# A change to a kernel

A Trainium2 kernel in Tile for eight cores. Each change is traced through the code before it is run; then its result is given, and at the end why.

## The inputs

From the reference program:

~~~python
D_MODEL = 1024
BATCH = 1
SEQ = 1024
DEPTH = 1
CHUNK = 64
A_HEADS = 8
A_KV_HEADS = 2
A_HEAD_DIM = 64
A_GROUP = A_HEADS // A_KV_HEADS
A_WINDOW = 128
A_WIN_CHUNKS = A_WINDOW // CHUNK
A_KEYS = A_WIN_CHUNKS * CHUNK
B_HEADS = 4
B_HEAD_DIM = 128
CONV_WIDTH = 4
PEER_HEADS = 8
N_KEYS = 128
N_EXPERTS = N_KEYS * N_KEYS
PEER_QUERY_DIM = 256
PEER_TOPK = 16
PEER_TOKEN_BLOCK = 128
LN_EPS = 1e-5
NORM_EPS = 1e-6
DN_ALPHA = (2 * DEPTH) ** 0.25
DN_BETA = (8 * DEPTH) ** -0.25
A_Q_W = A_HEADS * A_HEAD_DIM
A_KV_W = A_KV_HEADS * A_HEAD_DIM
B_W = B_HEADS * B_HEAD_DIM
MIX_WIDTH = A_Q_W + B_W
IN_WIDTHS = (A_Q_W, A_KV_W, A_KV_W, 3 * B_W, B_W, B_HEADS, B_HEADS)
IN_PROJ_W = sum(IN_WIDTHS)
IN_SPLITS = tuple(int(s) for s in np.cumsum(IN_WIDTHS)[:-1])
kernel_name = 'hybrid_swa_gdn_peer_deepnorm'
~~~

The reference program's inputs, by name, type and shape, before any split over the cores:

~~~text
x: bfloat16 [1, 1024, 1024]
ln_in_g: bfloat16 [1024]
ln_in_b: bfloat16 [1024]
w_in: bfloat16 [1, 1024, 2824]
conv_w: bfloat16 [1, 4, 1536]
a_sinks: bfloat16 [1, 8]
b_a_log: bfloat16 [1, 4]
b_dt_bias: bfloat16 [1, 4]
b_norm_w: bfloat16 [1, 128]
w_out: bfloat16 [1, 1024, 1024]
ln1_g: bfloat16 [1, 1024]
ln1_b: bfloat16 [1, 1024]
w_query: bfloat16 [1, 1024, 2048]
sub_keys: bfloat16 [1, 8, 2, 128, 128]
expert_u: bfloat16 [1, 16384, 1024]
expert_v: bfloat16 [1, 16384, 1024]
ln2_g: bfloat16 [1, 1024]
ln2_b: bfloat16 [1, 1024]
~~~

## The kernel

This version passes the check below. Parts that the changes do not touch are left out, as marked.

~~~python
import numpy as np
import ml_dtypes
import concourse.bass as bass
import concourse.tile as tile
from concourse import mybir
BF = mybir.dt.bfloat16
F16 = mybir.dt.float16
F32 = mybir.dt.float32
I32 = mybir.dt.int32
ACT = mybir.ActivationFunctionType
OP = mybir.AluOpType
AX = mybir.AxisListType
GROUPS = [list(range(8))]
ALPHA = 2.0 ** 0.25
LN_EPS = 1e-5
NORM_EPS = 1e-6
PAIRS = [(a, 16 // (a + 1)) for a in range(8)]
NCAND = sum(n for _, n in PAIRS) + 8
LEVELS = 6
def input_shard_spec():
    eight = ("core_a", "core_b", "hbm")
    return {"expert_u": (None, eight, None), "expert_v": (None, eight, None)}
def _tables():
# ... lines 24 to 64 left out
    mrow[0] = -30000.0
    idt = np.eye(128).astype(np.float16)
    idb = np.concatenate([np.eye(128), np.broadcast_to(np.repeat(np.arange(128), 2)[None, :], (128, 256))], axis=1).astype(ml_dtypes.bfloat16)
    return idt, idb, cb, off, cf, foff, ci, flag, mrow
def kernel(tc, ins, outs):
    nc = tc.nc
    V, S, G, T, D = nc.vector, nc.scalar, nc.gpsimd, nc.tensor, nc.sync
# ... lines 72 to 89 left out
    keep = tc.alloc_tile_pool(name="keep", bufs=1)
    ps = tc.alloc_tile_pool(name="ps", bufs=6, space=bass.MemoryType.PSUM)
    def pst(name, dt=F32, tag="p", n=512):
        return ps.tile([128, n if dt == F32 else 2 * n], dt, name=name, tag=tag, bufs={"p": 5, "q": 2, "w": 1}[tag])
    def fl(ap):
        return ap.rearrange("p a b -> p (a b)")
    uT = keep.tile([128, 16, 8, 128], BF, name="uT")
    hAll = keep.tile([128, 8, 8, 128], F16, name="hAll")
    wb = keep.tile([128, 8, 2056], BF, name="wb", tag="b1")
    wat = keep.tile([128, 8, 768], BF, name="wat", tag="b2")
    hT1 = keep.tile([128, 8, 128], F16, name="hT1")
    sel4 = keep.tile([128, 896], F16, name="sel4")
    idt = sel4[:, 384:512]
    idb = keep.tile([128, 384], BF, name="idb")
    identb = idb[:, 0:128]
    iota2 = idb[:, 128:384]
    mhalf = keep.tile([128, 16], F32, name="mhalf")
    one1 = keep.tile([128, 1], F32, name="one1")
    g2b = keep.tile([128, 2, 256], BF, name="g2b")
    epsl = keep.tile([128, 1], F32, name="epsl")
    G.memset(epsl[:], LN_EPS / ALPHA ** 2)
    skT = keep.tile([128, 16, 128], BF, name="skT")
    cf = keep.tile([128, cf_np.shape[1]], F32, name="cf")
    ci = keep.tile([128, 128], I32, name="ci")
    colv = keep.tile([128, 80], F32, name="colv")
    wt0 = keep.tile([128, 512], F16, name="wt0")
    V.memset(wt0[:], 0.5)
    G.memset(sel4[:], 0.0)
    G.memset(mhalf[:], -0.5)
    G.memset(one1[:], 1.0)
    eps6 = keep.tile([128, 1], F32, name="eps6")
    G.memset(eps6[:], NORM_EPS)
    w1 = tc.alloc_tile_pool(name="w1", bufs=1)
    wa = tc.alloc_tile_pool(name="wa", bufs=1)
    xo = wa.tile([128, 1024], BF, name="xo")
    xh = wa.tile([64, 1024], BF, name="xh")
    vecs = wa.tile([128, 128], BF, name="vecs")
# ... lines 127 to 136 left out
    flag = w1.tile([128, 1], F32, name="flag")
    mrow = w1.tile([128, 1], F32, name="mrow")
    msk = w1.tile([128, 8], F32, name="msk")
    D.dma_start(out=flag[:], in_=flag_d[bass.ds(pid, 1), :, :].rearrange("o p f -> (o p) f"))
    def wload(t, c0, c1, base):
        D.dma_start(out=t[:, :, c0 - base:c1 - base], in_=w_in[:, c0:c1].rearrange("(k p) c -> p k c", p=128))
    wload(wb, 1280, 1792, 768)
    wload(wb, 2816, 2824, 768)
    small = w1.tile([128, 16], BF, name="small")
    D.dma_start(out=small[:, 8:12], in_=ins["b_a_log"][0:1, :].to_broadcast([128, 4]))
    D.dma_start(out=small[:, 12:16], in_=ins["b_dt_bias"][0:1, :].to_broadcast([128, 4]))
    D.dma_start(out=cf[:], in_=cf_d[:, :])
    cb = w1.tile([128, cb_np.shape[1]], F16, name="cb")
# ... lines 150 to 152 left out
    wload(wat, 0, 768, 0)
    D.dma_start(out=small[:, 0:8], in_=ins["a_sinks"][0:1, :].to_broadcast([128, 8]))
    D.dma_start(out=mrow[:], in_=mrow_d[bass.ds(pid, 1), :, :].rearrange("o p f -> (o p) f"))
    wload(wb, 2304, 2816, 768)
    D.dma_start(out=cb[:, off["bias"]:], in_=cb_d[:, off["bias"]:])
    D.dma_start(out=msk[:], in_=msk_d[bass.ds(pid, 1), :, :].rearrange("o p f -> (o p) f"))
    nw = w1.tile([128, 128], BF, name="nw")
    D.dma_start(out=nw[:], in_=ins["b_norm_w"][0:1, :].to_broadcast([128, 128]))
    wo = w1.tile([128, 8, 1024], BF, name="wo")
    skn = w1.tile([128, 16, 128], BF, name="skn")
    D.dma_start(out=ci[:], in_=ci_d[:, :])
    D.dma_start(out=skn[:], in_=sk[:, :, :, :].rearrange("h p n c -> n (h p) c"))
    def uload(a, b):
        D.dma_start(out=uT[:, a:b, :, :].rearrange("p e k c -> p e (k c)"), in_=eu[128 * a:128 * b, :].rearrange("(e p) d -> p e d", p=128))
# ... lines 167 to 169 left out
    def C(k, a=0, n=128):
        return cb[:, off[k] + a:off[k] + a + n]
    def CF(k, a=0, n=128):
        return cf[:, foff[k] + a:foff[k] + a + n]
    def b4(ap, n=4):
        return ap.unsqueeze(1).to_broadcast([128, n, 128])
    def rsq(out, in_, eps, scale=1.0):
        n, m = out.shape[0], out.shape[1]
        V.tensor_scalar(out, in_, scale, eps, OP.mult, OP.add)
        V.reciprocal(out, out)
        S.activation(out, out, ACT.Sqrt)
    def stats(srcs, n, nm, pool, eps):
        st = pool.tile([n, len(srcs), 6], F32, name="st" + nm)
        mv = pool.tile([n, 2], F32, name="mv" + nm)
        rs = pool.tile([n, 1], F32, name="rs" + nm)
        nb = pool.tile([n, 1], F32, name="nb" + nm)
        for i in range(len(srcs)):
            V.bn_stats(st[:, i, :], srcs[i])
        V.bn_aggr(mv[:], fl(st[:]))
        rsq(rs[:], mv[:, 1:2], eps)
        V.scalar_tensor_tensor(nb[:], mv[:, 0:1], -1.0, rs[:], OP.mult, OP.mult)
        return mv, rs, nb
    ET = mybir.EngineType
    order = tc.manual_schedule(engines={ET.PE, ET.Activation, ET.DVE})
    order.__enter__()
    cp = (V.tensor_copy, S.copy)
    pwarm = pst("pwarm", tag="w")
    def warm(n):
        for _ in range(n):
            T.matmul(pwarm[:], wt0[:, 0:128], wt0[:], start=True, stop=True)
    def warms(n):
        for _ in range(n):
            T.matmul(pwarm[:, 0:128], wt0[:, 0:128], wt0[:, 0:128], start=True, stop=True)
    S.preload_act_table_set("sqrt_and_others")
    warm(8)
    xno = wa.tile([128, 1024], F16, name="xno")
    xnh = wa.tile([64, 1024], F16, name="xnh")
# ... lines 207 to 209 left out
    jk = wa.tile([64, 1024], BF, name="jk")
    sto = w1.tile([128, 2, 6], F32, name="sto")
    mvo = w1.tile([128, 2], F32, name="mvo")
    rso = w1.tile([128, 1], F32, name="rso")
    mvh = w1.tile([64, 4], F32, name="mvh")
# ... lines 215 to 223 left out
    dg = wa.tile([128, 12, 4, 128], BF, name="dg")
    BLK = [4, 5, 6, 7, 8, 9, 10, 11, 0, 1, 2, 3]
    def mkdg(b, eng):
        sc = colv[:, 32 + b:80:12].unsqueeze(2).to_broadcast([128, 4, 128])
        eng.tensor_tensor(dg[:, b, :, :], b4(identb), sc, OP.mult)
    S.preload_act_table_set("natural_log_exp_and_others")
    V.tensor_scalar(xno[:], xo[:], mvo[:, 0:1], rso[:], OP.subtract, OP.mult)
    V.tensor_scalar(xnh[:], xh[:], mvh[:, 1:2], mvh[:, 3:4], OP.add, OP.mult)
    hT = w1.tile([128, 8, 192], F16, name="hT")
    warm(2)
    for ks in (range(0, 5), range(5, 8)):
        ph = pst("ph", F16)
        b0_ = ks[0]
        for k in ks:
            T.transpose(ph[:, 192 * (k - b0_) + 64:192 * (k - b0_) + 192], xno[:, 128 * k:128 * (k + 1)], idt)
        for k in ks:
            T.transpose(ph[:, 192 * (k - b0_):192 * (k - b0_) + 64], xnh[:, 128 * k:128 * (k + 1)], sel4[0:64, 384:448])
        for k in ks:
            src = ph[:, 192 * (k - b0_):192 * (k - b0_) + 192]
            if k < 5:
                V.tensor_scalar(hT[:, k, :], src, colv[:, k:k + 1], colv[:, 8 + k:9 + k], OP.mult, OP.add)
            else:
                S.activation(hT[:, k, :], src, ACT.Identity, bias=colv[:, 8 + k:9 + k], scale=colv[:, k:k + 1])
# ... lines 247 to 250 left out
    xc = wa.tile([128, 12, 131], F16, name="xc")
    pcs = {}
    def chan(n, eng=None):
        if n % 2 == 0:
            pcs[n // 2] = pst("pc")
        pc = pcs[n // 2]
        b = n % 2
        c0 = 128 * BLK[n]
        for k in range(8):
            T.matmul(pc[:, 131 * b:131 * (b + 1)], wb[:, k, c0:c0 + 128], hT[:, k, 61:192], start=k == 0, stop=k == 7)
        if eng:
            eng(fl(xc[:, n - 1:n + 1, :]), pc[:, 0:262])
    qkv = w1.tile([128, 12, 128], F16, name="qkv")
    zs = w1.tile([128, 512], F16, name="zs")
    def conv(g, half=None):
        if half != 1:
            pcs["cv"] = pst("pcv")
        pcv = pcs["cv"]
        for b in range(4):
            if half is not None and b // 2 != half:
                continue
            s = 4 * g + b
            for tp in range(4):
                T.matmul(pcv[:, 128 * b:128 * (b + 1)], xc[:, s, tp:tp + 128], dg[:, BLK[s], tp, :], start=tp == 0, stop=tp == 3)
        if half != 0:
            S.activation(fl(qkv[:, BLK[4 * g]:BLK[4 * g] + 4, :]), pcv[:], ACT.Silu)
    eg = w1.tile([128, 16], F32, name="eg")
    decT = w1.tile([128, 4, 128], F16, name="decT")
    ab = w1.tile([128, 8], F32, name="ab")
    gt = w1.tile([128, 8, 4], F32, name="gt")
    eal = w1.tile([128, 4], F32, name="eal")
    beta = w1.tile([128, 4], F32, name="beta")
    nbeta = w1.tile([128, 4], F32, name="nbeta")
    gu = wa.tile([128, 4, 128], F32, name="gu")
    gg = gt[:, 4, :]
    sq = wa.tile([128, 8, 128], F16, name="sq")
    ssq = w1.tile([128, 8], F32, name="ssq")
    rq = w1.tile([128, 8], F32, name="rq")
    fac = w1.tile([128, 24], F32, name="fac")
    qk = w1.tile([128, 4, 4, 128], F16, name="qk", tag="t4")
    wk = w1.tile([128, 4, 2, 128], F16, name="wk")
    kd = w1.tile([128, 4, 128], F16, name="kd")
    qkT = w1.tile([128, 4, 4, 128], F16, name="qkT")
    dgl = w1.tile([128, 2, 4, 128], F16, name="dgl")
    qa = w1.tile([128, 8, 128], F16, name="qa")
    G.memset(qa[:], 0.0)
    mT = w1.tile([128, 4, 128], F16, name="mT")
    inT = w1.tile([128, 4, 128], F16, name="inT")
    cnT = w1.tile([128, LEVELS, 4, 128], F16, name="cnT", tag="t8")
    dT = w1.tile([128, 4, 128], F16, name="dTl")
    dn = w1.tile([128, 4, 128], F16, name="dnl")
    ka = w1.tile([128, 192], F16, name="ka")
    va0 = w1.tile([128, 128], F16, name="va0")
    kk = w1.tile([128, 2, 192], F16, name="kk")
    va1 = w1.tile([64, 128], F16, name="va1")
    def l2s(o):
        V.tensor_tensor(sq[:, o:o + 4, :], qkv[:, o:o + 4, :], qkv[:, o:o + 4, :], OP.mult)
    def l2(o):
        V.tensor_reduce(ssq[:, o:o + 4], sq[:, o:o + 4, :], AX.X, OP.add)
        if o:
            S.activation(rq[:, o:o + 4], ssq[:, o:o + 4], ACT.Ln, bias=eps6[:])
            S.activation(rq[:, o:o + 4], rq[:, o:o + 4], ACT.Exp, scale=-0.5)
        else:
            V.tensor_scalar(rq[:, o:o + 4], ssq[:, o:o + 4], NORM_EPS, None, OP.add)
            G.tensor_tensor(rq[:, o:o + 4], rq[:, o:o + 4], mhalf[:, 0:4], OP.pow)
    def scl(dst, o, f):
        V.tensor_tensor(dst, qkv[:, o:o + 4, :], f.unsqueeze(2).to_broadcast([128, 4, 128]), OP.mult)
    def tr4(n, eng):
        pt = pst("pt", F16)
        for h in range(4):
            T.transpose(pt[:, 128 * h:128 * (h + 1)], qk[:, n, h, :], idt)
        eng(fl(qkT[:, n, :, :]), pt[:, 0:512])
    S.activation(eal[:], small[:, 8:12], ACT.Exp)
    pab = pst("pab")
    for k in range(8):
        T.matmul(pab[:, 0:8], hT[:, k, 64:192], wb[:, k, 2048:2056], start=k == 0, stop=k == 7)
    chan(0)
    V.tensor_copy(ab[:], pab[:, 0:8])
    V.tensor_tensor(gt[:, 0, :], ab[:, 0:4], small[:, 12:16], OP.add)
    V.tensor_scalar(gt[:, 1, :], gt[:, 0, :], -1.0, None, OP.mult)
    V.tensor_tensor(gt[:, 1, :], gt[:, 1, :], gt[:, 0, :], OP.max)
    S.activation(gt[:, 5, :], ab[:, 4:8], ACT.Exp, scale=-1.0)
    S.activation(gt[:, 2, :], gt[:, 1, :], ACT.Exp, scale=-1.0)
    S.activation(gt[:, 2, :], gt[:, 2, :], ACT.Ln, bias=one1[:])
    S.preload_act_table_set("silu_and_others")
    chan(1, V.tensor_copy)
    chan(2)
    chan(3, V.tensor_copy)
    V.scalar_tensor_tensor(gt[:, 3, :], gt[:, 0, :], 0.0, gt[:, 2, :], OP.max, OP.add)
    V.scalar_tensor_tensor(gt[:, 4, :], gt[:, 3, :], -1.0, eal[:], OP.mult, OP.mult)
    for h in range(4):
        V.tensor_scalar(gu[:, h, :], CF("up"), gg[:, h:h + 1], None, OP.mult)
    conv(0)
    pg = pst("pg")
    T.matmul(pg[:, 0:4], CF("tri"), gg, start=True, stop=True)
    T.matmul(pg[:, 4:8], CF("up"), gg, start=True, stop=True)
    T.matmul(pg[:, 8:12], CF("cm", 0), gg, start=True, stop=True)
    T.matmul(pg[:, 12:16], CF("cm", 128), gg, start=True, stop=True)
    pd = pst("pd")
    for h in range(4):
        T.matmul(pd[:, 128 * h:128 * (h + 1)], gu[:, h, :], CF("tri"), start=True, stop=True)
    S.preload_act_table_set("natural_log_exp_and_others")
    l2s(4)
    l2(4)
    V.tensor_scalar(gt[:, 5, :], gt[:, 5, :], 1.0, None, OP.add)
    V.reciprocal(beta[:], gt[:, 5, :])
    V.tensor_scalar(nbeta[:], beta[:], -1.0, None, OP.mult)
    V.tensor_scalar(gt[:, 6, :], beta[:], 2.0, None, OP.mult)
    scl(qk[:, 2, :, :], 4, rq[:, 4:8])
    V.tensor_tensor(mT[:], b4(idt), gt[:, 6, :].unsqueeze(2).to_broadcast([128, 4, 128]), OP.mult)
    S.activation(eg[:], pg[:, 0:16], ACT.Exp)
    S.activation(fl(decT[:]), pd[:], ACT.Exp)
    chan(4)
    tr4(2, S.copy)
    pbb = pst("pbb")
    T.matmul(pbb[:], wt0[:, 0:128], fl(mT[:]), start=True, stop=True)
    chan(5, S.copy)
    V.tensor_tensor(qk[:, 3, :, :], pbb[:].rearrange("p (a b) -> p a b", a=4), decT[:], OP.mult)
    V.tensor_tensor(cnT[:, 0, :, :], qk[:, 3, :, :], b4(C("lv", 0)), OP.mult)
    pkk = pst("pkk")
    for h in range(4):
        T.matmul(pkk[:, 128 * h:128 * (h + 1)], qkT[:, 2, h, :], qkT[:, 2, h, :], start=True, stop=True)
    pk4 = pkk[:].rearrange("p (a b) -> p a b", a=4)
    V.tensor_tensor(dT[:], pk4, cnT[:, 0, :, :], OP.mult)
    V.tensor_tensor(dT[:], dT[:], b4(idt), OP.add)
    V.tensor_tensor(mT[:], pk4, qk[:, 3, :, :], OP.mult)
    chan(6)
    chan(7, S.copy)
    pt = pst("ptd", F16)
    for h in range(4):
        T.transpose(pt[:, 128 * h:128 * (h + 1)], dT[:, h, :], idt)
    V.tensor_copy(fl(dn[:]), pt[:, 0:512])
    V.tensor_tensor(cnT[:, 1, :, :], mT[:], b4(C("lv", 128)), OP.mult)
    V.tensor_tensor(fac[:, 12:16], rq[:, 4:8], beta[:], OP.mult)
    V.tensor_tensor(fac[:, 16:20], fac[:, 12:16], eg[:, 0:4], OP.mult)
    V.scalar_tensor_tensor(fac[:, 20:24], rq[:, 4:8], -1.0, eg[:, 4:8], OP.mult, OP.mult)
    S.preload_act_table_set("silu_and_others")
    chan(8)
    conv(1)
    G.tensor_tensor(kd[:], qkv[:, 4:8, :], fac[:, 20:24].unsqueeze(2).to_broadcast([128, 4, 128]), OP.mult)
    for c in range(2):
        G.tensor_tensor(dgl[:, c, :, :], b4(idt), eg[:, 8 + 4 * c:12 + 4 * c].unsqueeze(2).to_broadcast([128, 4, 128]), OP.mult)
    bia = C("bias", 0, 1536).rearrange("p (h e) -> p h e", h=8)
    G.tensor_scalar(bia[:, :, 0:64], bia[:, :, 0:64], mrow[:], None, OP.add)
    def f_qa(js):
        def f():
            if js[0] == 0:
                pcs["qa"] = pst("pq", tag="q")
            pq = pcs["qa"]
            for j in js:
                for k in range(8):
                    T.matmul(pq[:, 128 * j:128 * (j + 1)], wat[:, k, 128 * j:128 * (j + 1)], hT[:, k, 64:192], start=k == 0, stop=k == 7)
            if js[-1] == 3:
                S.activation(qa[0:64, 0:8:2, :], pq[0:64, :].rearrange("p (a b) -> p a b", a=4), ACT.Copy, scale=0.125)
                S.activation(qa[64:128, 1:8:2, :], pq[64:128, :].rearrange("p (a b) -> p a b", a=4), ACT.Copy, scale=0.125)
        return f
    def f_ka():
        pk = pst("pk", tag="q")
        for k in range(8):
            T.matmul(pk[:, 0:192], wat[:, k, 512:640], hT[:, k, :], start=k == 0, stop=k == 7)
        V.tensor_copy(ka[:], pk[:, 0:192])
    def f_va():
        pcs["va"] = pst("pva", tag="q")
        for k in range(8):
            T.matmul(pcs["va"][:, 0:128], hT[:, k, 0:128], wat[:, k, 640:768], start=k == 0, stop=k == 7)
        V.tensor_copy(va0[:], pcs["va"][:, 0:128])
    def f_vb():
        pvb = pst("pvb", tag="q")
        for k in range(8):
            T.matmul(pvb[0:64, 0:128], hT[:, k, 128:192], wat[:, k, 640:768], start=k == 0, stop=k == 7)
        V.tensor_copy(va1[:], pvb[0:64, 0:128])
    def f_z(n):
        if n == 0:
            pcs["z"] = pst("pz", tag="q")
        for k in range(4 * n, 4 * n + 4):
            T.matmul(pcs["z"][:], hT[:, k, 64:192], wb[:, k, 1536:2048], start=k == 0, stop=k == 7)
        if n:
            pass
    def f_wv(h0):
        for h in (h0, h0 + 1):
            S.activation(wk[:, h, 0, :], qkv[:, 8 + h, :], ACT.Copy, scale=nbeta[:, h:h + 1])
    def f_kbe():
        scl(wk[:, :, 1, :], 4, fac[:, 16:20])
    def f_q0():
        G.tensor_scalar(fac[:, 0:4], rq[:, 0:4], 128.0 ** -0.5, None, OP.mult)
        G.tensor_tensor(fac[:, 4:8], fac[:, 0:4], eg[:, 0:4], OP.mult)
        for n in range(2):
            G.tensor_tensor(qk[:, n, :, :], qkv[:, 0:4, :], fac[:, 4 * n:4 * n + 4].unsqueeze(2).to_broadcast([128, 4, 128]), OP.mult)
        G.tensor_tensor(inT[:], decT[:], b4(C("triT")), OP.mult)
    def f_cn(l):
        return lambda: V.tensor_tensor(cnT[:, l, :, :], mT[:], b4(C("lv", 128 * l)), OP.mult)
    fills = [[f_cn(2), lambda: chan(9, V.tensor_copy)], [f_cn(3), lambda: chan(10), lambda: chan(11, S.copy)],
             [lambda: conv(2, 0), f_cn(4)], [lambda: conv(2, 1), f_kbe],
             [f_qa((0,)), lambda: l2s(0), lambda: f_wv(0)], [f_qa((1,)), lambda: l2(0), lambda: f_wv(2)],
             [f_qa((2,)), f_cn(5), f_q0], [f_qa((3,))],
             [f_ka], [f_va]]
    cur = [(dT[:, 2 * g:2 * g + 2, :], dn[:, 2 * g:2 * g + 2, :]) for g in range(2)]
    for l in range(1, LEVELS):
        ys = []
        for g in range(2):
            py = pst("py")
            for h in range(2):
                T.matmul(py[:, 128 * h:128 * (h + 1)], cnT[:, l, 2 * g + h, :], cur[g][1][:, h, :], start=True, stop=g == 0)
                if g:
                    T.matmul(py[:, 128 * h:128 * (h + 1)], idt, idt, start=False, stop=True)
            y = w1.tile([128, 2, 128], F16, name="y%d%d" % (g, l % 2))
            if g:
                S.copy(fl(y[:]), py[:, 0:256])
            else:
                V.tensor_tensor(y[:], py[:, 0:256].rearrange("p (a b) -> p a b", a=2), b4(idt, 2), OP.add)
            ys.append(y)
        for f in fills[2 * l - 2]:
            f()
        new = []
        for g in range(2):
            last = l == LEVELS - 1
            pn = pst("pn")
            for h in range(2):
                T.matmul(pn[:, 128 * h:128 * (h + 1)], ys[g][:, h, :], cur[g][0][:, h, :], start=True, stop=True)
                if not last:
                    T.matmul(pn[:, 256 + 128 * h:256 + 128 * (h + 1)], cur[g][0][:, h, :], ys[g][:, h, :], start=True, stop=True)
            nx = w1.tile([128, 2, 2, 128], F16, name="nx%d%d" % (g, l % 2))
            w = 256 if last else 512
            cp[g](nx[:].rearrange("p a b c -> p (a b c)")[:, 0:w], pn[:, 0:w])
            new.append((nx[:, 0, :, :], nx[:, 1, :, :]))
        cur = new
        for f in fills[2 * l - 1]:
            f()
    def f_kk():
        pk2 = pst("pk2", tag="q")
        for n in range(2):
            T.matmul(pk2[:, 192 * n:192 * (n + 1)], C("dup", 128 * n), ka[:], start=True, stop=True)
        S.copy(fl(kk[:]), pk2[:, 0:384])
    def DT(h):
        return cur[h // 2][0][:, h % 2, :]
    wa.release()
    wm = tc.alloc_tile_pool(name="wm", bufs=1, reuse_waits="tile")
    wkc = wm.tile([128, 4, 2, 128], F16, name="wkc")
    for hh in range(2):
        pw = pst("pw")
        for h in range(2):
            T.matmul(pw[:, 256 * h:256 * (h + 1)], DT(2 * hh + h), fl(wk[:, 2 * hh + h, :, :]), start=True, stop=True)
        cp[hh](wkc[:, 2 * hh:2 * hh + 2, :, :].rearrange("p a b c -> p (a b c)"), pw[:])
    aT = wm.tile([128, 2, 4, 128], F16, name="aT")
    a0 = wm.tile([128, 4, 128], F16, name="a0")
    b0 = wm.tile([128, 4, 128], F16, name="b0")
    def op_d(c):
        pa = pst("pa")
        T.matmul(pa[:], idt, fl(dgl[:, c, :, :]), start=True, stop=False, skip_group_check=True)
        return pa
    def op_a(c, l_, r_, dst, eng, pa=None):
        pa = pa or op_d(c)
        for h in range(4):
            T.matmul(pa[:, 128 * h:128 * (h + 1)], l_(h), r_(h), start=False, stop=True, skip_group_check=True)
        eng(dst, pa[:])
    r0, r1 = slice(0, 64), slice(64, 128)
    pa1 = op_d(1)
    f_vb()
    op_a(1, lambda h: wkc[r1, h, 1, :], lambda h: kd[r1, h, :], fl(aT[:, 1, :, :]), V.tensor_copy, pa1)
    pb = pst("pb")
    for h in range(4):
        T.matmul(pb[:, 128 * h:128 * (h + 1)], kd[r0, h, :], wkc[r0, h, 0, :], start=True, stop=True)
    S.copy(fl(b0[:]), pb[:])
    op_a(0, lambda h: kd[r0, h, :], lambda h: wkc[r0, h, 1, :], fl(a0[:]), V.tensor_copy)
    pbt = pst("pbt", tag="q")
    for h in range(4):
        T.matmul(pbt[:, 128 * h:128 * (h + 1)], kd[r1, h, :], wkc[r1, h, 0, :], start=h == 0, stop=False, skip_group_check=True)
    f_kk()
    atb = wm.tile([128, 1024], F16, name="atb", tag="ab2")
    for h in range(4):
        T.matmul(pbt[:, 128 * h:128 * (h + 1)], aT[:, 1, h, :], b0[:, h, :], start=False, stop=True, skip_group_check=True)
    S.copy(atb[:, 512:1024], pbt[:])
    for g in range(2):
        pat = pst("pat")
        for h in (2 * g, 2 * g + 1):
            T.matmul(pat[:, 128 * (h % 2):128 * (h % 2) + 128], a0[:, h, :], aT[:, 1, h, :], start=True, stop=True)
        cp[g](atb[:, 256 * g:256 * (g + 1)], pat[:, 0:256])
    S.preload_act_table_set("exp_and_others")
    sAll = hAll[:].rearrange("p r k t -> p r (k t)")
    with tc.collective(replica_groups=GROUPS, shared_outs=[sAll], sems=1) as cc:
        inc = cc.remote_dma_broadcast_einops(sAll, atb[:], remote_sem=cc.sems[0], repeat="R p f -> S p R f")
        cc.wait_inc(cc.sems[0], inc, acquire=[sAll])
    wqs = keep.tile([128, 8, 2048], BF, name="wqs", tag="b1")
    G.tensor_copy(wqs[:, :, 0:1], sAll[:, :, 0:1])
    for k in range(8):
        D.dma_start(out=wqs[:, k, :], in_=wq[128 * k:128 * (k + 1), :])
    nws = wm.tile([128, 128], F16, name="nws")
    zw = wm.tile([128, 4, 128], F16, name="zw")
    mx = wm.tile([128, 8], F32, name="mx")
    nmx = wm.tile([128, 8], F32, name="nmx")
    esk = wm.tile([128, 8], F32, name="esk")
    den = wm.tile([128, 8], F32, name="den")
    prT = wm.tile([128, 8, 128], F16, name="prT", tag="a2")
    prT2 = wm.tile([64, 8, 128], F16, name="prT2")
    yt = wm.tile([128, 1024], F16, name="yt")
    yT = wm.tile([128, 8, 128], F16, name="yT")
    mid = wm.tile([128, 8, 128], F16, name="mid")
    G.tensor_tensor(mid[:, 4:8, :], b4(idt), msk[:, 4:8].unsqueeze(2).to_broadcast([128, 4, 128]), OP.mult)
    G.tensor_tensor(mid[:, 1:4, :], b4(idt, 3), msk[:, 1:4].unsqueeze(2).to_broadcast([128, 3, 128]), OP.mult)
    zc = wm.tile([128, 512], F16, name="zc")
    def f_u(e, eng=None):
        for m in range(2):
            pt = pst("pu", BF)
            for k in range(4):
                T.transpose(pt[:, 128 * k:128 * (k + 1)], uT[:, e, 4 * m + k, :], identb)
            (eng or cp[m])(fl(uT[:, e, 4 * m:4 * m + 4, :]), pt[:, 0:512])
    def f_ue(e, m, eng):
        pt = pst("pu", BF)
        for k in range(4):
            T.transpose(pt[:, 128 * k:128 * (k + 1)], uT[:, e, 4 * m + k, :], identb)
        return lambda: eng(fl(uT[:, e, 4 * m:4 * m + 4, :]), pt[:, 0:512])
    def f_uh(e, m, eng):
        f_ue(e, m, eng)()
    tr4(1, S.copy)
    for g2 in range(4):
        p_ = pst("psc")
        h0 = 4 * (g2 // 2) + g2 % 2
        T.matmul(p_[:, 0:384], idt, bia[:, h0:h0 + 3:2, :], start=True, stop=False, skip_group_check=True)
        for u in range(2):
            h = h0 + 2 * u
            T.matmul(p_[:, 192 * u:192 * (u + 1)], qa[:, h, :], kk[:, h // 4, :], start=False, stop=True, skip_group_check=True)
        hs = slice(h0, h0 + 3, 2)
        V.tensor_reduce(mx[:, hs], p_[:, 0:384].rearrange("p (u e) -> p u e", u=2), AX.X, OP.max)
        V.tensor_tensor(mx[:, hs], mx[:, hs], small[:, hs], OP.max)
        V.tensor_scalar(nmx[:, hs], mx[:, hs], -1.0, None, OP.mult)
        if g2 == 0:
            pr = w1.tile([128, 8, 192], F16, name="pr", tag="t8")
        for u in range(2):
            h = h0 + 2 * u
            S.activation(pr[:, h, :], p_[:, 192 * u:192 * u + 192], ACT.Exp, bias=nmx[:, h:h + 1], accum_out=den[:, h:h + 1])
    V.tensor_tensor(esk[:], small[:, 0:8], nmx[:], OP.add)
    S.activation(esk[:], esk[:], ACT.Exp)
    f_z(0)
    f_z(1)
    kcT = wm.tile([128, 4, 128], F16, name="kcT")
    pkc = pst("pkc", tag="q")
    for h in range(4):
        T.matmul(pkc[:, 128 * h:128 * (h + 1)], wk[:, h, 1, :], DT(h), start=True, stop=True)
    V.tensor_copy(fl(kcT[:]), pkc[:])
    tr4(0, V.tensor_copy)
    pa0 = op_d(0)
    S.activation(zs[:], pcs["z"][:], ACT.Tanh, scale=0.5)
    op_a(0, lambda h: wkc[r0, h, 1, :], lambda h: kd[r0, h, :], fl(aT[:, 0, :, :]), S.copy, pa0)
    V.tensor_tensor(den[:], den[:], esk[:], OP.add)
    V.tensor_scalar(den[:], den[:], ALPHA, None, OP.mult)
    S.preload_act_table_set("sqrt_and_others")
    pm = []
    def pm_gen():
        for n in range(2):
            p_ = pst("pm", tag="q")
            pm.append(p_)
            T.matmul(p_[:], idt, hres[:, 512 * n:512 * (n + 1)], start=True, stop=False)
            yield
        for n in range(2):
            for k in range(4):
                T.matmul(pm[n][:], yT[:, k, :], wo[:, k, 512 * n:512 * (n + 1)], start=False, stop=False)
                yield
    pmg = pm_gen()
    def pmf(n):
        for _ in range(n):
            next(pmg, None)
    pt = pst("ptp", F16)
    for h in (0, 2, 1, 3, 4, 6, 5, 7):
        T.transpose(pt[:, 128 * h:128 * (h + 1)], pr[:, h, 0:128], idt)
    V.tensor_copy(fl(prT[:]), pt[:])
    V.scalar_tensor_tensor(zs[:], zs[:], 1.0, pcs["z"][:], OP.add, OP.mult)
    pt = pst("ptp2", F16)
    for h in range(8):
        T.transpose(pt[0:64, 128 * h:128 * (h + 1)], pr[:, h, 128:192], idt)
    V.tensor_copy(fl(prT2[:]), pt[0:64, :])
    pqk = pst("pqk")
    for h in range(4):
        T.matmul(pqk[:, 128 * h:128 * (h + 1)], qkT[:, 2, h, :], qkT[:, 0, h, :], start=True, stop=True)
    hres = wm.tile([128, 1024], F16, name="hres", tag="a2")
    def f_res():
        pt = pst("pres", F16)
        for k in range(8):
            T.transpose(pt[:, 128 * k:128 * (k + 1)], hT[:, k, 64:192], idt)
        return lambda: V.tensor_copy(hres[:], pt[:])
    def f_pya():
        pya = pst("pya")
        for h in range(8):
            kv = h // 4
            T.matmul(pya[:, 64 * h:64 * h + 64], prT[:, h, :], va0[:, 64 * kv:64 * kv + 64], start=h == 0, stop=False, skip_group_check=True)
        for h in range(8):
            kv = h // 4
            T.matmul(pya[:, 64 * h:64 * h + 64], prT2[:, h, :], va1[:, 64 * kv:64 * kv + 64], start=False, stop=True, skip_group_check=True)
        return lambda: V.tensor_tensor(yt[:, 0:512].rearrange("p (h d) -> p h d", h=8), pya[:].rearrange("p (h d) -> p h d", h=8),
                                       den[:].unsqueeze(2).to_broadcast([128, 8, 64]), OP.mult)
    st = wm.tile([128, 3, 512], F16, name="sstate")
    a5 = wm.tile([128, 4, 128], F16, name="a5n")
    a4 = wm.tile([128, 4, 128], F16, name="a4n")
    yc = wm.tile([128, 512], F16, name="yc")
    cc_ = wm.tile([128, 512], F16, name="ccomp")
    def X(r, a=0, n=512):
        return sAll[:, r, a:a + n]
    def B(r, a=0, n=512):
        return sAll[:, r, 512 + a:512 + a + n]
    def stR(r):
        return B(0) if r == 1 else st[:, r - 2, :]
    pY, pC = pst("pY", tag="q"), pst("pC", tag="q")
    pS = {}
    def mm(out, l_, r_, start=False, stop=False):
        T.matmul(out, l_, r_, start=start, stop=stop, skip_group_check=True)
    def heads(out, l_, r_, hs=range(4), stop=True, o=0, start=False):
        for h in hs:
            c = slice(128 * h, 128 * (h + 1))
            mm(out[:, 128 * h - o:128 * (h + 1) - o], l_[:, c], r_[:, c], stop=stop, start=start and h == hs[0])
    def pair(nm, add):
        p_ = [pst(nm), pst(nm)]
        mm(p_[1][:, 0:256], idt, add(1), start=True)
        return p_
    def evict(dst, p_, add):
        V.tensor_tensor(dst[:, 0:256], p_[0][:, 0:256], add(0), OP.add)
        S.copy(dst[:, 256:512], p_[1][:, 0:256])
    def addB(r):
        return lambda g: B(r, 256 * g, 256)
    def scanB(r):
        pS[r] = pair("pS", addB(r))
    def scan(r):
        for g in range(2):
            heads(pS[r][g], X(r), stR(r), (2 * g, 2 * g + 1), o=256 * g, start=g == 0)
        evict(stR(r + 1), pS[r], addB(r))
    def toSel(f):
        for g in range(2):
            f(g, psel[g])
    def pick(r, src, start=False):
        toSel(lambda g, p_: mm(p_[:, 0:256], mid[:, r, :], src[:, 256 * g:256 * (g + 1)], start=start))
    def apply(l_, r_):
        toSel(lambda g, p_: heads(p_, l_, r_, (2 * g, 2 * g + 1), o=256 * g))
    mm(pY[:], mid[:, 5, :], b4(idt), start=True)
    mm(pC[:], mid[:, 4, :], b4(idt), start=True)
    scanB(1)
    scan(1)
    V.scalar_tensor_tensor(zc[:].rearrange("p (a b) -> p a b", a=4), X(6).rearrange("p (a b) -> p a b", a=4), msk[:, 7:8], b4(mid[:, 6, :]), OP.mult, OP.add)
    pA5, pA4 = pst("pA5", F16), pst("pA4", F16)
    for h in range(4):
        T.transpose(pA5[:, 128 * h:128 * (h + 1)], X(5, 128 * h, 128), idt)
    S.copy(fl(a5[:]), pA5[:, 0:512])
    for h in range(4):
        T.transpose(pA4[:, 128 * h:128 * (h + 1)], X(4, 128 * h, 128), idt)
    scanB(2)
    scan(2)
    V.tensor_copy(fl(a4[:]), pA4[:, 0:512])
    heads(pY, fl(a5[:]), zc)
    S.copy(yc[:], pY[:])
    psel = [pst("psel", tag="w"), pst("psel")]
    pick(1, B(0), start=True)
# ... lines 699 to 701 left out
    heads(pC, fl(a4[:]), yc)
    S.copy(cc_[:], pC[:])
    V.reciprocal(den[:], den[:])
    V.tensor_tensor(inT[:], pqk[:].rearrange("p (a b) -> p a b", a=4), inT[:], OP.mult)
    apply(yc, B(4))
# ... lines 707 to 709 left out
    G.tensor_scalar(nws[:], nw[:], 0.5 / ALPHA, None, OP.mult)
    G.tensor_tensor(zw[:], zs[:].rearrange("p (h d) -> p h d", h=4), b4(nws[:]), OP.mult)
    so = wm.tile([128, 2, 512], F16, name="so")
    vn = wm.tile([128, 512], F16, name="vn")
    apply(cc_, stR(4))
    def addV(g):
        return wkc[:, 2 * g:2 * g + 2, 0, :]
    b0f = fl(b0[:])
    pS1 = pair("pS1", lambda g: b0f[:, 256 * g:256 * (g + 1)])
    def f_psk(m, eng):
        pt = pst("psk", BF)
        for n in range(8):
            T.transpose(pt[:, 128 * n:128 * (n + 1)], skn[:, 8 * m + n, :], identb)
        return lambda: eng(fl(skT[:, 8 * m:8 * m + 8, :]), pt[:])
    f_yt = f_pya()
    for g in range(2):
        cp[g](so[:, 0, 256 * g:256 * (g + 1)], psel[g][:, 0:256])
    f_yt()
    for g in range(2):
        for h in range(2):
            hh = 2 * g + h
            mm(pS1[g][:, 128 * h:128 * (h + 1)], aT[:, 0, hh, :], so[:, 0, 128 * hh:128 * (hh + 1)], start=hh == 0, stop=True)
    evict(so[:, 1, :], pS1, lambda g: b0f[:, 256 * g:256 * (g + 1)])
    f_ev = f_res()
    pvn = pair("pvn", addV)
    for c in range(2):
        r = slice(64 * c, 64 * c + 64)
        for hh in range(4):
            hs = slice(128 * hh, 128 * (hh + 1))
            o_ = slice(128 * (hh % 2), 128 * (hh % 2) + 128)
            T.matmul(pvn[hh // 2][r, o_], kcT[:, hh, r], so[:, c, hs], start=hh == 0, stop=True, skip_group_check=True)
    evict3 = lambda a: a.rearrange("p (a b) -> p a b", a=2)
    V.tensor_tensor(evict3(vn[:, 0:256]), evict3(pvn[0][:, 0:256]), addV(0), OP.add)
    S.copy(vn[:, 256:512], pvn[1][:, 0:256])
    f_ev()
    pwarm = pst("pwarm", tag="w")
# ... lines 746 to 751 left out
    for k in range(4):
        T.transpose(pt[:, 128 * k:128 * (k + 1)], yt[:, 128 * k:128 * (k + 1)], idt)
    S.copy(fl(yT[:, 0:4, :]), pt[:, 0:512])
    for hh in range(4):
        T.matmul(pot[hh // 2][:, 128 * (hh % 2):128 * (hh % 2) + 128], inT[:, hh, :], vn[:, 128 * hh:128 * hh + 128], start=False, stop=True, skip_group_check=True)
    osq = wm.tile([128, 128], F32, name="osq")
    oss = wm.tile([128, 4], F32, name="oss")
    oz = wm.tile([128, 512], F32, name="oz", tag="ab2")
# ... lines 760 to 764 left out
    pmf(10)
    V.tensor_scalar(oss[:], oss[:], 1.0 / 128, NORM_EPS, OP.mult, OP.add)
    V.reciprocal(oss[:], oss[:])
    S.activation(oss[:], oss[:], ACT.Sqrt)
    for h in range(2):
# ... lines 770 to 772 left out
    for k in range(4):
        T.transpose(pts[k // 2][:, 128 * (k % 2):128 * (k % 2) + 128], yt[:, 512 + 128 * k:640 + 128 * k], idt)
    for g in range(2):
        cp[g](fl(yT[:, 4 + 2 * g:6 + 2 * g, :]), pts[g][:, 0:256])
    f_uh(0, 0, V.tensor_copy)
    f_uh(0, 1, V.tensor_copy)
    for c0, w in ((0, 512), (512, 512)):
        for k in range(4, 8):
            T.matmul(pm[c0 // 512][:, c0 % 512:c0 % 512 + w], yT[:, k, :], wo[:, k, c0:c0 + w], start=False, stop=k == 7)
    e0, e1 = f_psk(0, V.tensor_copy), f_psk(1, S.copy)
    mv1, rs1, nb1 = stats([pm[0][:], pm[1][:]], 128, "1", wm, LN_EPS / ALPHA ** 2)
    hn1 = wm.tile([128, 1024], F16, name="hn1", tag="a2")
# ... lines 785 to 788 left out
    for k in range(8):
        T.transpose(pts[k // 5][:, 128 * (k % 5):128 * (k % 5) + 128], hn1[:, 128 * k:128 * (k + 1)], idt)
    for k in range(8):
        src = pts[k // 5][:, 128 * (k % 5):128 * (k % 5) + 128]
        if k < 5:
            V.tensor_scalar(hT1[:, k, :], src, colv[:, 16 + k:17 + k], colv[:, 24 + k:25 + k], OP.mult, OP.add)
        else:
            S.activation(hT1[:, k, :], src, ACT.Identity, bias=colv[:, 24 + k:25 + k], scale=colv[:, 16 + k:17 + k])
# ... lines 797 to 808 left out
    w2 = tc.alloc_tile_pool(name="w2", bufs=1, reuse_waits="tile")
    vs = w2.tile([128, 16, 1024], BF, name="vs", tag="vs")
    gs = w2.tile([128, 8, 16, 128], BF, name="gs", tag="gs")
    tk = w2.tile([128, 8192], F32, name="tk", tag="gr")
    pos = [0]
    def carve(words, dt, pat=None, **kw):
        a = tk[:, pos[0]:pos[0] + words]
        pos[0] += words
        if dt != F32:
            a = a.bitcast(dt)
        return a.rearrange(pat, **kw) if pat else a
    qT = carve(1024, F16, "p (a b) -> p a b", a=16)
    sp = carve(2048, F32, "p (a b) -> p a b", a=16)
    def scores(m):
        pq = pst("pss", tag="q")
        for n in range(4):
            T.matmul(pq[:, 128 * n:128 * (n + 1)], qT[:, 4 * m + n, :], skT[:, 4 * m + n, :], start=True, stop=True)
        V.scalar_tensor_tensor(sp[:, 4 * m:4 * m + 4, :].bitcast(I32), pq[:].bitcast(I32).rearrange("p (a b) -> p a b", a=4), -128, b4(ci[:]), OP.bitwise_and, OP.bitwise_or)
    order = tc.manual_schedule(engines={ET.PE, ET.Activation, ET.DVE})
    order.__enter__()
    v16 = carve(256, F32, "p (a b) -> p a b", a=16)
    sp2 = carve(512, F32, "p (a b) -> p a b", a=4)
    def top16(m):
        for n in range(4 * m, 4 * m + 4):
            V.max(v16[:, n, 0:8], sp[:, n, :])
            V.match_replace(sp2[:, n % 4, :], v16[:, n, 0:8], sp[:, n, :], -3.0e38)
            V.max(v16[:, n, 8:16], sp2[:, n % 4, :])
    for m in range(4):
        pq = pst("pqq") if m else pq0
        for n in range(4 if m else 0):
            c0 = 128 * (4 * m + n)
            for k in range(8):
                T.matmul(pq[:, 128 * n:128 * (n + 1)], wqs[:, k, c0:c0 + 128], hT1[:, k, :], start=k == 0, stop=k == 7)
        S.copy(fl(qT[:, 4 * m:4 * m + 4, :]), pq[:])
        if m:
            scores(m - 1)
            top16(m - 1)
    act = keep.tile([128, 16, 1024], BF, name="act", tag="b1")
    ohb = keep.tile([128, 6, 1024], BF, name="ohb", tag="b2")
    G.tensor_copy(uT[:, 1:16, 0, 0:1], hAll[:, 0, 0, 0:15].unsqueeze(2))
    for a in range(1, 16):
        D.dma_start_transpose(out=uT[:, a, :, :], in_=eu[128 * a:128 * a + 128, :])
    G.tensor_copy(vs[:, :, 0:1], hAll[:, 0, 0, 0:16].unsqueeze(2))
    for e in range(4):
        D.dma_start(out=vs[:, 4 * e:4 * e + 4, :], in_=ev[512 * e:512 * (e + 1), :].rearrange("(i p) d -> p i d", p=128))
    G.tensor_copy(g2b[:, :, 0:1], hAll[:, 0, 0, 0:2].unsqueeze(2))
    for n, k in enumerate(("ln2_g", "ln2_b")):
        D.dma_start(out=g2b[:, n, :], in_=ins[k][0:1, :].rearrange("o (q c) -> o q c", q=4).to_broadcast([32, 4, 256]))
    groups = [(i, hf) for i in range(16) for hf in range(2)]
    gd = [0]
    def sgroup(n):
        for i, hf in groups[gd[0]:gd[0] + n]:
            pu = pst("pSu")
            for k in range(8):
                T.matmul(pu[:], uT[:, i, k, :], hAll[:, 4 * hf:4 * hf + 4, k, :], start=k == 0, stop=k == 7)
            S.activation(act[:, i, 512 * hf:512 * (hf + 1)], pu[:], ACT.Gelu)
        gd[0] += n
# ... lines 866 to 880 left out
    for eng, dst, A, B in ((G, cid, i1m, xx[:, :, 1, :]), (V, cand, vv[:, :, 0, :], vv[:, :, 1, :])):
        o = 0
        for a, n in PAIRS:
            eng.tensor_tensor(dst[:, :, o:o + n], A[:, :, a:a + 1].to_broadcast([128, 8, n]), B[:, :, 0:n], OP.add)
            o += n
        eng.tensor_tensor(dst[:, :, o:o + 8], A[:, :, 8:16], B[:, :, 0:1].to_broadcast([128, 8, 8]), OP.add)
    G.tensor_copy(cidi, cid)
    cm = carve(8, F32)
    V.tensor_scalar(cm, cand[:, :, 0], 0.25, None, OP.add)
    V.tensor_tensor(cand, cand, cm.unsqueeze(2).to_broadcast([128, 8, NCAND]), OP.subtract)
    V.scalar_tensor_tensor(cand.bitcast(I32), cand.bitcast(I32), -16384, cidi, OP.bitwise_and, OP.bitwise_or)
    c16 = carve(128, F32, "p (a b) -> p a b", a=8)
# ... lines 893 to 906 left out
    S.activation(ge, c16, ACT.Exp)
    V.tensor_reduce(gz, ge, AX.X, OP.add)
    V.reciprocal(gz, gz)
    V.tensor_tensor(sel[:, 2, :].rearrange("p (a b) -> p a b", a=8), ge, gz.unsqueeze(2).to_broadcast([128, 8, 16]), OP.mult)
    sgroup(1)
    pt = pst("psel", tag="q")
    for n in range(3):
        T.transpose(pt[:, 128 * n:128 * (n + 1)], sel[:, n, :], CF("ident"))
    selT = keep.tile([128, 3, 128], BF, name="selT")
    V.tensor_copy(fl(selT[:]), pt[:, 0:384])
    sgroup(1)
    NB = 8
    for b in range(128 // NB):
        t0 = b * NB
        o2 = ohb[:, 2 * (b % 3), :].rearrange("p (a i t) -> p a i t", a=NB // 2, t=2)
        o1 = ohb[:, 2 * (b % 3) + 1, :].rearrange("p (a i t) -> p a i t", a=NB // 2, t=2)
        io = iota2.rearrange("p (i t) -> p i t", t=2).unsqueeze(1).to_broadcast([128, NB // 2, 128, 2])
        def sl(n):
            return selT[:, n, t0:t0 + NB].rearrange("p (a t) -> p a t", t=2).unsqueeze(2).to_broadcast([128, NB // 2, 128, 2])
        V.tensor_tensor(o2, io, sl(1), OP.is_equal)
        V.tensor_tensor(o1, io, sl(0), OP.is_equal)
        V.tensor_tensor(o1, o1, sl(2), OP.mult)
        for q4 in range(NB // 4):
# ... lines 930 to 933 left out
            tt = t0 + 4 * q4
            S.copy(gs[:, :, :, tt:tt + 4].rearrange("p c i t -> p (c i) t"), pG[:].rearrange("p (t i) -> p i t", t=4))
        if b % 3:
            sgroup(1)
    gr = w2.tile([128, 8, 16, 128], BF, name="gr", tag="gr")
# ... lines 939 to 942 left out
    TPS = [32, 32, 24, 24, 16]
    NP = len(TPS)
    T0 = [sum(TPS[:n]) for n in range(NP)]
    psob = w2.tile([128, 8192], BF, name="pso", tag="gs")
# ... lines 947 to 958 left out
    def gmul(n, i0, i1):
        t = slice(T0[n], T0[n] + TPS[n])
        for r in range(0, 8, 4):
            a_ = act4[:, i0:i1, r:r + 4, t].rearrange("p i r t -> p r i t")
            V.tensor_tensor(a_, a_, gr[:, r:r + 4, i0:i1, t], OP.mult)
    def fsum(n):
# ... lines 965 to 968 left out
        if n < NP - 2:
            acc = sb[n][:, 256:256 + 16 * tp].bitcast(F32)
            V.tensor_reduce(acc, psr[n].rearrange("p r f -> p f r"), AX.X, OP.add)
            V.tensor_tensor(y.rearrange("p (j t q) -> p j q t", j=2, q=4), acc.rearrange("p (j q t) -> p j q t", j=2, q=4), hr, OP.add)
        else:
            T.matmul(pf[:, 0:8 * tp], idt, hr, start=True, stop=False)
            for r in range(8):
                T.matmul(pf[:, 0:8 * tp], identb, psr[n][:, r, :], start=False, stop=r == 7)
            V.tensor_copy(y.rearrange("p (j t q) -> p j q t", j=2, q=4), pf[:, 0:8 * tp].rearrange("p (j q t) -> p j q t", j=2, q=4))
        fst["pf"], fst["y"] = pf, y
    def ftr(n):
        m = 4 * TPS[n]
        py = pst("pfy", tag="q")
        for j in range(2):
            T.matmul(py[0:m, 128 * j:128 * (j + 1)], fst["y"][:, m * j:m * (j + 1)], idt, start=True, stop=True)
        st = w2.tile([128, 6], F32, name="stf%d" % n)
        mv = w2.tile([128, 2], F32, name="mvf%d" % n)
        V.bn_stats(st[0:m, :], py[0:m, 0:256])
        V.bn_aggr(mv[0:m, :], st[0:m, :])
        V.scalar_tensor_tensor(mv[0:m, 1:2], mv[0:m, 0:1], mv[0:m, 0:1], mv[0:m, 1:2], OP.mult, OP.add)
        fst["mv"], fst["py"] = mv, py
    def fout(n):
        D.dma_start(out=od[4 * T0[n]:4 * (T0[n] + TPS[n])], in_=fin[n])
    def fln(n):
        tp = TPS[n]
        m = 4 * tp
        pf, py, mv = fst["pf"], fst["py"], fst["mv"]
        T.matmul(pf[0:m, 256:258], CF("comb")[0:m, 0:m], mv[0:m, :], start=True, stop=True)
        ms = w2.tile([128, 4], F32, name="msf%d" % n)
# ... lines 998 to 1002 left out
        V.scalar_tensor_tensor(tmp, py[0:m, 0:256], mean, g2b[0:m, 0, :], OP.subtract, OP.mult)
        V.reciprocal(ms[0:m, 3:4], ms[0:m, 3:4])
        V.scalar_tensor_tensor(ob, tmp, ms[0:m, 3:4], g2b[0:m, 1, :], OP.mult, OP.add)
        with tc.collective(replica_groups=GROUPS, shared_outs=[fin[n]], sems=1) as cc:
            inc = cc.remote_dma_broadcast_einops(fin[n], ob, remote_sem=cc.sems[0], repeat="R p f -> S p R f")
# ... lines 1008 to 1042 left out
~~~

## The check

Each version is built for the chip and then run in the instruction-level simulator with its race detector on. The run must end, and the outputs must be finite and agree with the reference within bounds. A version can fail by a data race, a semaphore race, a deadlock, NaN or inf, wrong values, a read of memory that it has not written, or a refusal by the build. The simulator fills memory that was never written with NaN and refuses most reads of bytes that still belong to an earlier tile. Tile gives a tile its slot at its first write; tiles of one tag take their slots in the order in which the code first writes them, while other ready work may be reordered; a deadlock over slots is found when the kernel is built.

## Change 1, to the kernel above

~~~diff
--- before.py
+++ after.py
@@ -331,9 +331,14 @@
     V.tensor_tensor(gt[:, 1, :], gt[:, 1, :], gt[:, 0, :], OP.max)
     S.activation(gt[:, 5, :], ab[:, 4:8], ACT.Exp, scale=-1.0)
     S.activation(gt[:, 2, :], gt[:, 1, :], ACT.Exp, scale=-1.0)
+    V.tensor_scalar(gt[:, 5, :], gt[:, 5, :], 1.0, None, OP.add)
+    V.reciprocal(beta[:], gt[:, 5, :])
+    V.tensor_scalar(nbeta[:], beta[:], -1.0, None, OP.mult)
+    V.tensor_scalar(gt[:, 6, :], beta[:], 2.0, None, OP.mult)
     S.activation(gt[:, 2, :], gt[:, 2, :], ACT.Ln, bias=one1[:])
     S.preload_act_table_set("silu_and_others")
     chan(1, V.tensor_copy)
+    V.tensor_tensor(mT[:], b4(idt), gt[:, 6, :].unsqueeze(2).to_broadcast([128, 4, 128]), OP.mult)
     chan(2)
     chan(3, V.tensor_copy)
     V.scalar_tensor_tensor(gt[:, 3, :], gt[:, 0, :], 0.0, gt[:, 2, :], OP.max, OP.add)
@@ -352,18 +357,13 @@
     S.preload_act_table_set("natural_log_exp_and_others")
     l2s(4)
     l2(4)
-    V.tensor_scalar(gt[:, 5, :], gt[:, 5, :], 1.0, None, OP.add)
-    V.reciprocal(beta[:], gt[:, 5, :])
-    V.tensor_scalar(nbeta[:], beta[:], -1.0, None, OP.mult)
-    V.tensor_scalar(gt[:, 6, :], beta[:], 2.0, None, OP.mult)
     scl(qk[:, 2, :, :], 4, rq[:, 4:8])
-    V.tensor_tensor(mT[:], b4(idt), gt[:, 6, :].unsqueeze(2).to_broadcast([128, 4, 128]), OP.mult)
     S.activation(eg[:], pg[:, 0:16], ACT.Exp)
     S.activation(fl(decT[:]), pd[:], ACT.Exp)
+    pbb = pst("pbb")
+    T.matmul(pbb[:], wt0[:, 0:128], fl(mT[:]), start=True, stop=True)
     chan(4)
     tr4(2, S.copy)
-    pbb = pst("pbb")
-    T.matmul(pbb[:], wt0[:, 0:128], fl(mT[:]), start=True, stop=True)
     chan(5, S.copy)
     V.tensor_tensor(qk[:, 3, :, :], pbb[:].rearrange("p (a b) -> p a b", a=4), decT[:], OP.mult)
     V.tensor_tensor(cnT[:, 0, :, :], qk[:, 3, :, :], b4(C("lv", 0)), OP.mult)
@@ -386,7 +386,6 @@
     V.scalar_tensor_tensor(fac[:, 20:24], rq[:, 4:8], -1.0, eg[:, 4:8], OP.mult, OP.mult)
     S.preload_act_table_set("silu_and_others")
     chan(8)
-    conv(1)
     G.tensor_tensor(kd[:], qkv[:, 4:8, :], fac[:, 20:24].unsqueeze(2).to_broadcast([128, 4, 128]), OP.mult)
     for c in range(2):
         G.tensor_tensor(dgl[:, c, :, :], b4(idt), eg[:, 8 + 4 * c:12 + 4 * c].unsqueeze(2).to_broadcast([128, 4, 128]), OP.mult)
@@ -439,11 +438,11 @@
         G.tensor_tensor(inT[:], decT[:], b4(C("triT")), OP.mult)
     def f_cn(l):
         return lambda: V.tensor_tensor(cnT[:, l, :, :], mT[:], b4(C("lv", 128 * l)), OP.mult)
-    fills = [[f_cn(2), lambda: chan(9, V.tensor_copy)], [f_cn(3), lambda: chan(10), lambda: chan(11, S.copy)],
-             [lambda: conv(2, 0), f_cn(4)], [lambda: conv(2, 1), f_kbe],
-             [f_qa((0,)), lambda: l2s(0), lambda: f_wv(0)], [f_qa((1,)), lambda: l2(0), lambda: f_wv(2)],
-             [f_qa((2,)), f_cn(5), f_q0], [f_qa((3,))],
-             [f_ka], [f_va]]
+    fills = [[f_cn(2), lambda: conv(1, 0)], [f_cn(3), lambda: conv(1, 1), lambda: chan(9, V.tensor_copy)],
+             [lambda: chan(10), f_cn(4)], [lambda: chan(11, S.copy)],
+             [lambda: conv(2, 0), lambda: l2s(0)], [lambda: conv(2, 1), f_kbe],
+             [f_qa((0,)), f_cn(5), lambda: f_wv(0), lambda: l2(0)], [f_qa((1,)), lambda: f_wv(2), f_q0],
+             [f_qa((2,)), f_ka], [f_qa((3,)), f_va]]
     cur = [(dT[:, 2 * g:2 * g + 2, :], dn[:, 2 * g:2 * g + 2, :]) for g in range(2)]
     for l in range(1, LEVELS):
         ys = []
@@ -561,7 +560,7 @@
         return lambda: eng(fl(uT[:, e, 4 * m:4 * m + 4, :]), pt[:, 0:512])
     def f_uh(e, m, eng):
         f_ue(e, m, eng)()
-    tr4(1, S.copy)
+    tr4(1, V.tensor_copy)
     for g2 in range(4):
         p_ = pst("psc")
         h0 = 4 * (g2 // 2) + g2 % 2
~~~

### Trace

1. The diff in order.
 - Hunk 1 moves the beta arithmetic on `gt[:, 5, :]`, `beta`, `nbeta`, `gt[:, 6, :]` before the `Ln`, and the first `mT` write to just after `chan(1, ...)`.
 - Hunk 2 deletes the old copies of those lines and moves `pbb` (tag "p") with its matmul ahead of `chan(4)`.
 - Hunk 3 deletes the whole `conv(1)` after `chan(8)`.
 - Hunk 4 rewrites `fills`: `conv(1)` becomes two halves, and channels 9 to 11, `conv(2)`, `l2s(0)`, `l2(0)`, `f_wv`, `f_q0`, `f_qa`, `f_ka` move to other slots.
 - Hunk 5 evicts `tr4(1, ...)` with `V.tensor_copy` in place of `S.copy`.

2. Hunk 1: is every operand written before its new reader? `gt[:, 5, :]` comes from `S.activation(gt[:, 5, :], ab[:, 4:8], ACT.Exp, scale=-1.0)`, printed above the add. `beta` follows by `V.reciprocal`, and `nbeta` and `gt[:, 6, :]` follow from `beta`. The broadcast multiply reads `idt` and `gt[:, 6, :]`; shapes remain [128, 4, 128]. These are F32 and F16 SBUF operands on VectorE, the same instructions as before. Cross-engine waits are derived by Tile from those accesses, so the Exp orders the add.

3. Hunk 1 again: does the early `mT` value survive until its reader? The next write is `V.tensor_tensor(mT[:], pk4, qk[:, 3, :, :], OP.mult)`, and the only reader between is `T.matmul(pbb[:], wt0[:, 0:128], fl(mT[:]), ...)`. The rewrite depends on `qk[:, 3]`, itself made from `pbb`, so the old value has already been consumed.

4. Hunk 2: can the earlier `pbb` exhaust the five "p" slots? At its first write, `pg` and `pd` have readers (`eg` and `decT`) already emitted on ScalarE, and earlier `pcv` was evicted by the Silu of `conv(0)`. Then come `pc` for channels 4 and 5, and `pt` of `tr4(2, ...)`. Live together at most: `pg`, `pd`, `pbb`, `pc`, `pt`, which is five. `pg` and `pd` need no later PE work to be released. The VectorE reader of `pbb` stands after `chan(5, S.copy)`, but channel 5 needs no new slot, because `pcs[2]` is reused. `pkk` then takes a slot freed by an earlier reader. Nothing circular appears.

5. Hunk 3: who reads the v block between the old place of `conv(1)` and its new one? `conv(1)` writes `qkv[:, 8:12]`, since `BLK[4]` is 8. The two GpSimd instructions nearby read `qkv[:, 4:8, :]`, which `conv(0)` wrote, and `eg`. The v block is read only in `f_wv`, at `qkv[:, 8 + h, :]`. The removed block carried no explicit wait.

6. Hunk 4, trips of the level loop. Level l runs `fills[2 * l - 2]` between the y evictions and the pn matmuls, and `fills[2 * l - 1]` after the new pair.
 - l=1: fills[0] is cn(2) and `conv(1, 0)`; fills[1] is cn(3), `conv(1, 1)` and `chan(9, ...)`.
 - l=2: fills[2] is `chan(10)` and cn(4); fills[3] is `chan(11, S.copy)`.
 - l=3: fills[4] is `conv(2, 0)` and `l2s(0)`; fills[5] is `conv(2, 1)` and `f_kbe`.
 - l=4: fills[6] is qa 0, cn(5), wv(0) and `l2(0)`; fills[7] is qa 1, wv(2) and `f_q0`.
 - l=5: fills[8] is qa 2 and ka; fills[9] is qa 3 and va.
 The cnT levels: level 2 needs cn(2) from l=1, level 3 needs cn(3) from l=1, level 4 needs cn(4) from l=2, and level 5 needs cn(5) from l=4. Each is issued before its use.

7. The "p" slots at l=1: do tiles held open block pn? Channel 8's `pc` stays open until `chan(9, ...)`, and `pcv` of `conv(1, 0)` until `conv(1, 1)`. First writes are pc, py, py, pcv, pn: five. The second pn needs one release. Both py tiles are evicted by the y writes, emitted before the fill and depending on nothing later. Slots come from a free pool, so that pn proceeds. At l=2 only channel 10's `pc` stays open, and at l=3 only the `pcv`.

8. Do the convolutions find their inputs? `conv(1)` reads xc entries 4 to 7, evicted by `chan(5, S.copy)` and `chan(7, S.copy)`. `conv(2)` reads 8 to 11, evicted by `chan(9, ...)` at l=1 and `chan(11, S.copy)` at l=2, both before l=3.

9. Does `l2s(0)` at l=3 find the q block written? It executes `V.tensor_tensor(sq[:, o:o + 4, :], qkv[:, o:o + 4, :], qkv[:, o:o + 4, :], OP.mult)` with o=0, so it reads `qkv[:, 0:4]`. The writer of that block is `conv(2)`, since `BLK[8]` is 0. The write stands under `if half != 0: S.activation(fl(qkv[:, BLK[4 * g]:BLK[4 * g] + 4, :]), pcv[:], ACT.Silu)`. In `conv(2, 0)` half is 0: blocks b=0 and b=1 get matmuls into `pcv[:, 0:256]`, and the Silu is skipped. It is emitted only by `conv(2, 1)`, in fills[5], after l=3's pn work and after `l2s(0)` on the program trace.

10. Could another instruction have filled `qkv[:, 0:4]`? `conv(0)` writes 4 to 7 and `conv(1)` writes 8 to 11. No memset of `qkv` is printed, and `qkv` is declared after the left-out lines 247 to 250. No omitted lines lie between that declaration and this loop. Could reordering rescue it? Tile records dependencies in traced order, so the later Silu is a write after this read and must wait for it. VectorE is also under `manual_schedule`. The read therefore always comes first.

11. The consequence: the tile already has its slot from `conv(0)`, so no lack of placement stops the read at that point. A quarter-by-third part of the tile, 4 × 128 × 2 = 1024 bytes per partition, has no contents when read. The simulator's fill there is NaN, unless the bytes belonged to an earlier tile, which is likewise refused. Either way `sq[:, 0:4]` would feed `ssq`, `rq` and the q factors through `l2(0)`.

12. Remaining places. `f_wv(0)` and `f_wv(2)` follow `conv(1, 1)` and `nbeta`. `f_kbe` reads k and `fac[:, 16:20]`, long written. The "q" tag has two slots: `pq` is open from l=4 to fills[9], `pk` takes the other and is evicted by `V.tensor_copy(ka[:], ...)`, and `pva` follows it. That fits. `tr4(1, V.tensor_copy)` reads F16 PSUM into F16 SBUF; VectorE may read PSUM in any dtype, as the Trainium skill's page "PSUM — Partial Sum Buffer" states.

13. Weighing: the order changes in hunks 1, 2 and 5 and the slot counts close. The one fault is the move of `l2s(0)` ahead of the second half of `conv(2)`, and it is met on every schedule. NaN would be its downstream symptom, and a wrong norm a consequence after that; the first event is a VectorE read of `qkv[:, 0:4]` that nothing has written. The forecast is a failure by a read of unwritten memory.

Verdict before the run: it reads memory that it has not written, or goes out of bounds (chance of passing: 3 in 100).

### Result

The version read memory that it had not written, or went out of bounds.

~~~text
concourse.bass_interp.WorkerFailure: Worker process crashed during simulation: 1 (exit code 1), 2 (exit code 1), 3 (exit code 1), 4 (exit code 1), 5 (exit code 1), 6 (exit code 1), 7 (exit code 1), 8 (exit code 1)
Worker 1 raised RuntimeError: Attempt to read data for sbuf tensor qkv_267 (id: 44) accessed memory that's uninitialized
(The other workers' errors are in this exception's `raised`, and on stderr.)
~~~

## Trying a fix

Step 9 found this fault: the message's sbuf tensor `qkv_267` is `qkv`, read by `l2s(0)` before the Silu of `conv(2, 1)`. A repair has to put `l2s(0)` after `conv(2, 1)` and before `l2(0)`; the end of `fills[5]` does both.

~~~diff
--- before.py
+++ after.py
@@ -441,5 +441,5 @@
     fills = [[f_cn(2), lambda: conv(1, 0)], [f_cn(3), lambda: conv(1, 1), lambda: chan(9, V.tensor_copy)],
              [lambda: chan(10), f_cn(4)], [lambda: chan(11, S.copy)],
-             [lambda: conv(2, 0), lambda: l2s(0)], [lambda: conv(2, 1), f_kbe],
+             [lambda: conv(2, 0)], [lambda: conv(2, 1), f_kbe, lambda: l2s(0)],
              [f_qa((0,)), f_cn(5), lambda: f_wv(0), lambda: l2(0)], [f_qa((1,)), lambda: f_wv(2), f_q0],
              [f_qa((2,)), f_ka], [f_qa((3,)), f_va]]
~~~

The Silu of `conv(2, 1)` now writes `qkv[:, 0:4]` before `l2s(0)` reads it, and `l2(0)` in `fills[6]` still finds `sq` written before `wa.release()`. The patch adds no tile and no PSUM use. The remaining risk is a fault hidden behind the first; a pass is likely. Chance of passing: 93 in 100.

The patched version passed the check.

The pass confirms that the order of `l2s(0)` and `conv(2, 1)` was the fault and that the rest of the change stands beside it; it proves no hunk alone, and the patched version was not run on a chip. The patch cures the fault. It gives up only the place of `l2s(0)` in `fills[4]`. The head of `fills[6]`, before `l2(0)`, would serve as well.

## Why change 1 failed

Tile's dependency tracking decides the case, together with the check's statement about unwritten memory: accesses are ordered as traced, so a writer traced later waits for the read instead of feeding it. In the starting kernel `conv(2, 1)` stood in `fills[3]` and `l2s(0)` in `fills[4]`, which protected the read. A chip would presumably square whatever bytes SBUF held there into `ssq`, `rq` and the q factors, giving wrong values (not run).

The trace in hindsight. Steps 9 and 10 decided it: the skipped Silu under `if half != 0`, and the finding that nothing else writes blocks 0 to 3.

Step 11 is false at "A quarter-by-third part of the tile": four of twelve blocks is one third; its 1024 bytes per partition is right. Step 1 is false in saying that `l2s(0)` and `f_ka` move to other slots: they stay in `fills[4]` and `fills[8]`, while `f_kbe`, which it does not list, moves. Step 13 has the move the wrong way round for the same reason: the second half of `conv(2)` was moved behind `l2s(0)`. Step 5 is inexact at "The two GpSimd instructions nearby": the `kd` multiply alone reads `qkv[:, 4:8, :]`, with `fac[:, 20:24]`; the `dgl` multiply stands in a loop of two and reads `eg`, and the `bia` add, also on GpSimd, reads neither.

No step rests on unseen lines beyond step 10's remark that none lie between declaration and loop. The failing version reached the simulation, and a deadlock over slots is found when the kernel is built, so the finding of steps 4, 7 and 12 that the slots do not block held; the patched version, which adds no tile, passed as well.

To carry over. When a helper is split into halves and it or its consumers are moved among fill lists, find which half contains the eviction that writes the destination, and check that every reader that needs the value it writes is traced after that half.
